# A change to a kernel

A Trainium2 kernel in Tile for eight cores. Each change is traced through the code before it is run; then its result is given, and at the end why.

## The inputs

From the reference program:

~~~python
D_MODEL = 1024
BATCH = 1
SEQ = 1024
DEPTH = 1
CHUNK = 64
D_MIX = D_MODEL
D_ATTN = D_MIX // 2
D_SSM = D_MIX - D_ATTN
HEAD_DIM = 64
N_Q_HEADS = D_ATTN // HEAD_DIM
N_KV_HEADS = 2
GQA_GROUP = N_Q_HEADS // N_KV_HEADS
D_KV = N_KV_HEADS * HEAD_DIM
WINDOW = 128
WINDOW_CHUNKS = WINDOW // CHUNK
SSM_GROUP_CH = 16
N_SSM_GROUPS = D_SSM // SSM_GROUP_CH
SSM_STATE = 64
D_IN_PROJ = D_ATTN + 2 * D_KV + D_SSM
D_FF = 2816
EPS = 1e-6
DT_MIN = 1e-3
DT_MAX = 1e-1
kernel_name = "hymba_swa_sink_s5_macaron"
~~~

The reference program's inputs, by name, type and shape, before any split over the cores:

~~~text
x: bfloat16 [1, 1024, 1024]
ff1_norm: bfloat16 [1, 1024]
ff1_w_gate: bfloat16 [1, 1024, 2816]
ff1_w_up: bfloat16 [1, 1024, 2816]
ff1_w_down: bfloat16 [1, 2816, 1024]
mix_norm: bfloat16 [1, 1024]
w_in: bfloat16 [1, 1024, 1280]
sink: bfloat16 [1, 8]
a_re: bfloat16 [1, 32, 64]
a_im: bfloat16 [1, 32, 64]
b_re: bfloat16 [1, 32, 64, 16]
b_im: bfloat16 [1, 32, 64, 16]
c_re: bfloat16 [1, 32, 16, 64]
c_im: bfloat16 [1, 32, 16, 64]
d_skip: bfloat16 [1, 512]
log_dt: bfloat16 [1, 32]
w_glu: bfloat16 [1, 512, 512]
b_glu: bfloat16 [1, 512]
attn_out_norm: bfloat16 [1, 512]
ssm_out_norm: bfloat16 [1, 512]
w_out: bfloat16 [1, 1024, 1024]
ff2_norm: bfloat16 [1, 1024]
ff2_w_gate: bfloat16 [1, 1024, 2816]
ff2_w_up: bfloat16 [1, 1024, 2816]
ff2_w_down: bfloat16 [1, 2816, 1024]
final_norm: bfloat16 [1024]
~~~

## The kernel

This version passes the check below. Parts that the changes do not touch are left out, as marked.

~~~python
import math
import numpy as np
import concourse.bass as bass
import concourse.tile as tile
from concourse import mybir
from concourse.kernels.custom_comms.operand import DstId, remote_transfer
from concourse.libnrt import (
    PhysicalAddress,
    TRN2_NUM_CORES_PER_NODE,
    get_dma_mask_from_physical,
    logical_to_physical_core_id,
)
F32 = mybir.dt.float32
BF16 = mybir.dt.bfloat16
ALU = mybir.AluOpType
ACT = mybir.ActivationFunctionType
AX = mybir.AxisListType
GROUPS = [list(range(8))]
EPS = 1e-6
D = 1024
KT = 8
NM = 11
DEPTH = 4
MAGIC = 12582912.0
TWO_PI = 6.2831845
NODE = TRN2_NUM_CORES_PER_NODE
SLOT_ALIKE = all(
# ... lines 28 to 30 left out
def exch(tc, cc, dsts, plan, incs, ns=1500):
    recv = cc[0].sems[cc[1]]
    cc[1] += 1
    cc = cc[0]
# ... lines 35 to 83 left out
def kernel(tc, ins, outs):
# ... lines 85 to 89 left out
    V, gp, sp, act = nc.vector, nc.gpsimd, nc.sync, nc.scalar
# ... lines 91 to 97 left out
    tau_np = np.tile(np.concatenate([np.arange(9), np.arange(7, -1, -1), np.arange(128)])[None].astype(np.float32), (128, 1))
# ... lines 99 to 102 left out
    c_flag = nc.inline_tensor(flag_np, name="c_flag")
    with ExitStack() as es:
        wp = es.enter_context(tc.tile_pool(name="wp", bufs=1))
        cp = es.enter_context(tc.tile_pool(name="cp", bufs=1))
        wk = es.enter_context(tc.tile_pool(name="wk", bufs=1))
        sg_pool = es.enter_context(tc.tile_pool(name="sgp", bufs=2))
        PS = bass.MemoryType.PSUM
        pg_ = es.enter_context(tc.tile_pool(name="pg", bufs=2, space=PS))
        pd_ = es.enter_context(tc.tile_pool(name="pd", bufs=2, space=PS))
        pm_ = es.enter_context(tc.tile_pool(name="pm", bufs=4, space=PS))
        def mbank(shape, dt=F32, name="mb"):
            return pm_.tile(shape, dt, tag="m", name=name)
        def dbank():
            return pd_.tile([128, 512], F32, tag="d", name="db")
        def pt2(name, shape, dt=F32):
            return wk.tile(shape, dt, name=name)
        HF = [slice(0, 64), slice(64, 128)]
        OWN, PRT = HF
        mhalf = cp.tile([128, 1], F32, name="mhalf")
        V.memset(mhalf[:], -0.5)
        warm = cp.tile([128, 1], F32, name="warm")
        def gain_bc(nm, src, ld, tag=None):
            t = cp.tile([128, D], BF16, name=nm, tag=tag or nm)
            ld(out=t[:], in_=src.partition_broadcast(128))
            return t
        def gain_half(nm, src, ld):
            t = cp.tile([128, 512], BF16, name=nm)
            for j in range(2):
                ld(out=t[HF[j], :], in_=src[j * 512:(j + 1) * 512].partition_broadcast(64))
            return t
        g1 = gain_bc("g1", ins["ff1_norm"][0], act.dma_start)
        cst = cp.tile([128, 913], BF16, name="cst")
        act.dma_start(out=cst[:], in_=c_cst[:])
        ident = cst[:, 0:128]
        TAU = cst[:, 640:785]
        pid_s = sp.partition_id()
        xin = [cp.tile([128, D], BF16, name="xin%d" % h) for h in range(2)]
        own_t = pid_s * 64
        prt_t = (pid_s // 2) * 128 + ((pid_s + 1) % 2) * 64
        def load_x(h):
            xh = ins["x"][0, 512 * h:512 * (h + 1), :]
            sp.dma_start(out=xin[h][OWN, :], in_=xh[bass.ds(own_t, 64), :])
            sp.dma_start(out=xin[h][PRT, :], in_=xh[bass.ds(prt_t, 64), :])
        xres = [cp.tile([128, 512], BF16, name="xres%d" % h) for h in range(2)]
        def load_xres(h):
            xh = ins["x"][0, 512 * h:512 * (h + 1), :]
            for j in range(2):
                sp.dma_start(out=xres[h][HF[j], :], in_=xh[bass.ds(own_t, 64), j * 512:(j + 1) * 512])
        stg = cp.tile([128, 83], BF16, name="stg")
        cl = cp.tile([32, 2, 128], BF16, name="cl")
        bglr = cp.tile([1, 512], BF16, name="bglr")
        flag = cp.tile([128, 1], F32, name="flag")
        def small_loads_a():
            act.dma_start(out=stg[:, 2:4], in_=ins["a_im"][0].rearrange("(q g) p -> (g p) q", g=2))
            for g in range(2):
                act.dma_start(out=stg[g * 64:(g + 1) * 64, 4:6], in_=ins["log_dt"][0].rearrange("(q g) -> g q", g=2)[g].partition_broadcast(64))
            act.dma_start(out=stg[:, 0:2], in_=ins["a_re"][0].rearrange("(q g) p -> (g p) q", g=2))
        def small_loads_c():
            for h in range(2):
                gp.dma_start(out=stg[h * 64:(h + 1) * 64, 70:71], in_=ins["d_skip"][0].rearrange("(c o) -> c o", o=1))
            gp.dma_start(out=stg[:, 71:75], in_=ins["attn_out_norm"][0].rearrange("(k p) -> p k", p=128))
            gp.dma_start(out=stg[:, 75:79], in_=ins["ssm_out_norm"][0].rearrange("(k p) -> p k", p=128))
            for e in range(2):
                gp.dma_start(out=stg[e * 64:(e + 1) * 64, 79:83], in_=ins["sink"][0].rearrange("(c e) -> e c", e=2)[e].partition_broadcast(64))
            gp.dma_start(out=bglr[:], in_=ins["b_glu"][:])
            pid_g = gp.partition_id()
            gp.dma_start(out=flag[:], in_=c_flag[bass.ds(pid_g, 1), :].partition_broadcast(128).rearrange("p a b -> p (a b)"))
        def small_loads_b():
            for k, nm in enumerate(("b_re", "b_im")):
                gp.dma_start(out=stg[:, 6 + 32 * k:38 + 32 * k].rearrange("p (q h) -> p q h", q=2), in_=ins[nm][0].rearrange("(q g) p h -> (g p) q h", g=2))
            for k, nm in enumerate(("c_re", "c_im")):
                for q in range(2):
                    gp.dma_start(out=cl[q * 16:(q + 1) * 16, k, :].rearrange("h (g p) -> h g p", g=2), in_=ins[nm][0, 2 * q:2 * q + 2].rearrange("g h p -> h g p"))
        flight = []
        def paced(out, in_):
            i = sp.dma_start(out=out, in_=in_)
            if len(flight) >= DEPTH:
                tc.add_manual_dep(
                    i.ins, flight[-DEPTH].ins.name,
                    mybir.DependencyInfo(mybir.DependencyClass.Sync, mybir.DependencyReason.DATA),
                    reason="loads in flight")
            flight.append(i)
        def load_gu(wgd, wud, mid=None):
            gs, us = [], []
            for i in range(6):
                w = 256 if i < 5 else 128
                g = wp.tile([128, KT, w], BF16, tag="ag%d" % i, name="wg%d" % i)
                u = wp.tile([128, KT, w], BF16, tag="au%d" % i, name="wu%d" % i)
                n = 2 if i < 5 else 1
                for t, d in ((g, wgd), (u, wud)):
                    v = d[0, :, i * 256:i * 256 + w].rearrange("(k p) f -> p k f", p=128)
                    for j in range(n):
                        ks = slice(j * KT // n, (j + 1) * KT // n)
                        paced(t[:, ks, :], v[:, ks, :])
                gs.append(g)
                us.append(u)
                if mid and i == 0:
                    mid()
            return gs, us
        def load_d(wdd):
            ds_ = []
            for i in range(6):
                n = 2 if i < 5 else 1
                t = wp.tile([128, n, D], BF16, tag="ad%d" % i, name="wd%d" % i)
                for j in range(n):
                    paced(t[:, j, :], wdd[0, (2 * i + j) * 128:(2 * i + j + 1) * 128, :])
                ds_.append(t)
            return ds_
        small_loads_a()
        load_x(0)
        f1g, f1u = load_gu(ins["ff1_w_gate"], ins["ff1_w_up"], lambda: load_x(1))
        for h in range(2):
            load_xres(h)
        f1d = load_d(ins["ff1_w_down"])
        gmix = gain_half("gmix", ins["mix_norm"][0], paced)
        w_in = wp.tile([128, KT, 1280], BF16, name="w_in")
        w_out = wp.tile([128, KT, D], BF16, name="w_out")
        w_glu = wp.tile([128, 4, 512], BF16, name="w_glu")
        def load_k(t, src, lo, hi, step):
            v = src[0, :, lo:hi].rearrange("(k p) f -> p k f", p=128)
            for k in range(0, t.shape[1], step):
                paced(t[:, k:k + step, lo:hi], v[:, k:k + step, :])
        load_k(w_in, ins["w_in"], 768, 1280, 2)
        load_k(w_in, ins["w_in"], 512, 768, 4)
        load_k(w_in, ins["w_in"], 0, 512, 2)
        load_k(w_glu, ins["w_glu"], 0, 512, 2)
        load_k(w_out, ins["w_out"], 0, D, 1)
        def load_f2():
            g2 = gain_half("g2", ins["ff2_norm"][0], paced)
            f2g, f2u = load_gu(ins["ff2_w_gate"], ins["ff2_w_up"])
            f2d = load_d(ins["ff2_w_down"])
            gf = gain_half("gf", ins["final_norm"][:], paced)
            return g2, f2g, f2u, f2d, gf
        ones = cp.tile([128, 1], BF16, name="ones")
        V.memset(ones[:], 1.0 / 512)
        onesr = cp.tile([1, 64], BF16, name="onesr")
        V.memset(onesr[:], 1.0)
        def rstd_of(ss, rows, eps, name):
            e = wk.tile([128, 1], F32, name=name + "_e")
            r = wk.tile([128, 1], F32, name=name + "_r")
            if len(ss) == 2:
                V.scalar_tensor_tensor(e[rows], ss[0], eps, ss[1], ALU.add, ALU.add)
            else:
                V.tensor_scalar(e[rows], ss[0], eps, None, ALU.add)
            gp.tensor_tensor(r[rows], e[rows], mhalf[rows], ALU.pow)
            return r
        def norm_scale(xt, rows, gbc, h, name, dve=False):
            ss = wk.tile([128, 2], F32, name=name + "_ss")
            xs = wk.tile([128, D], BF16, tag="xs%d" % h, name=name + "_xs")
            for i in range(2):
                sl = slice(i * 512, (i + 1) * 512)
                if dve:
                    V.scalar_tensor_tensor(xs[rows, sl], xt[rows, sl], 1.0 / D, xt[rows, sl], ALU.mult, ALU.mult, accum_out=ss[rows, i:i + 1])
                else:
                    act.activation(xs[rows, sl], xt[rows, sl], ACT.Square, scale=1.0 / 32, accum_out=ss[rows, i:i + 1])
            r = rstd_of([ss[rows, 0:1], ss[rows, 1:2]], rows, EPS, name)
            for i in range(2):
                sl = slice(i * 512, (i + 1) * 512)
                V.scalar_tensor_tensor(xs[rows, sl], xt[rows, sl], r[rows], gbc[rows, sl], ALU.mult, ALU.mult)
            return xs
        pairs = cp.tile([128, 128], F32, name="pairs")
        def norm_sq(xt, h, name):
            ss = wk.tile([128, 1], F32, name=name + "_ss")
            ys = wk.tile([128, 512], BF16, tag="ys%d" % h, name=name + "_ys")
            act.activation(ys[:], xt[:], ACT.Square, scale=1.0 / 32, accum_out=ss[:])
            return ss, ys
        def norm_r(n, name):
            pss = mbank([128, 1])
            nc.tensor.matmul(pss[:], pairs[:], n[0][:], start=True, stop=True)
            return rstd_of([pss[:]], slice(0, 128), EPS, name)
        def norm_y(n, xt, r, gh):
            V.scalar_tensor_tensor(n[1][:], xt[:], r[:], gh[:], ALU.mult, ALU.mult)
            return n[1]
        def norm_own(xt, gh, h, name):
            n = norm_sq(xt, h, name)
            return norm_y(n, xt, norm_r(n, name), gh)
        def transpose_own(ys, dst):
            pt = mbank([128, 4, 128], BF16)
            for a in range(4):
                nc.tensor.transpose(pt[:, a, :], ys[:, a * 128:(a + 1) * 128], ident)
            pv = pt[:].rearrange("p a (b t) -> p a b t", b=2)
            act.copy(dst[:, 0:2], pv[:, 0:2])
            V.tensor_copy(dst[:, 2:4], pv[:, 2:4])
        def transpose_rows(xs, rows, dst):
            n = rows.stop - rows.start
            for i in range(2):
                pt = mbank([128, 4, n], BF16)
                for k in range(4):
                    kt = i * 4 + k
                    nc.tensor.transpose(pt[:, k, :], xs[rows, kt * 128:(kt + 1) * 128], ident[rows, rows])
                if i == 0:
                    act.copy(dst[:, 0:4, :], pt[:])
                else:
                    V.tensor_copy(dst[:, 4:8, :], pt[:])
        def gu(gs, us, xv, hT, i):
            n = 2 if i < 5 else 1
            ps = pg_.tile([128, 2, 2, 128], F32, tag="g", name="ps")
            for b in range(n):
                for j, w in enumerate((gs, us)):
                    for kt in range(KT):
                        nc.tensor.matmul(ps[:, j, b, :], w[i][:, kt, b * 128:(b + 1) * 128], xv(kt), start=(kt == 0), stop=(kt == KT - 1))
            th = sg_pool.tile([128, 2, 128], F32, tag="th", name="th")
            act.activation(th[:, 0:n, :], ps[:, 0, 0:n, :], ACT.Tanh, scale=0.5)
            tm = sg_pool.tile([128, 2, 128], F32, tag="tm", name="tm")
            f2 = lambda ap: ap.rearrange("p b t -> p (b t)")
            V.scalar_tensor_tensor(f2(tm[:, 0:n, :]), f2(th[:, 0:n, :]), 1.0, f2(ps[:, 0, 0:n, :]), ALU.add, ALU.mult)
            V.tensor_tensor(hT[:, 2 * i:2 * i + n, :], tm[:, 0:n, :], ps[:, 1, 0:n, :], ALU.mult)
        X = [wk.tile([128, 512], F32, name="X%d" % h) for h in range(2)]
        T = [wk.tile([128, 512], F32, name="T%d" % h) for h in range(2)]
        def down_steps(ds_, hT, resid, h, snd):
            for j in range(2):
                sl = slice(j * 512, (j + 1) * 512)
                ps = dbank()
                for m in range(NM):
                    nc.tensor.matmul(ps[:], hT[:, m, :], ds_[m // 2][:, m % 2, sl], start=(m == 0), stop=(m == NM - 1))
                    if m == NM - 1:
                        act.copy(snd[PRT, sl], ps[PRT, :])
                        V.scalar_tensor_tensor(T[h][HF[j], :], ps[OWN, :], 0.25, resid[HF[j], :], ALU.mult, ALU.add)
                    yield
        def take(gen, n):
            for _ in range(n):
                next(gen, None)
        def new_snd(h, name):
            return wk.tile([128, D], BF16, tag="xs%d" % h, name=name + "snd")
        def down(ds_, hT, resid, h, snd):
            for _ in down_steps(ds_, hT, resid, h, snd):
                pass
        def swap(snd, h):
            rcv = RCV[h]
            exch(tc, CX[0], [rcv[:]], lambda r: [(r ^ 1, snd[PRT, j * 512:(j + 1) * 512], rcv[HF[j], :], 8) for j in range(2)], 16)
        def join(h):
            V.scalar_tensor_tensor(X[h][:], RCV[h][:], 0.25, T[h][:], ALU.mult, ALU.add)
        def f1_T(h, xs):
            xT = XTB[h][:].rearrange("p (k t) -> p k t", k=KT)
            transpose_rows(xs, slice(0, 128), xT)
            return xT
        def new_h(h):
            return wk.tile([128, NM, 128], BF16, tag="hT%d" % h, name="hT")
        khal = [wk.tile([128, 2, 64], BF16, name="khal%d" % h) for h in range(3)]
        vhal = [wk.tile([64, 128], BF16, name="vhal%d" % h) for h in range(3)]
        V.memset(khal[0][:], 0.0)
        V.memset(vhal[0][:], 0.0)
        RCV = [wk.tile([128, 512], BF16, name="rcv%d" % h) for h in range(2)]
        XTB = [wk.tile([128, D], BF16, name="xTb%d" % h) for h in range(2)]
        CX = [None]
        P = {}
        stf = wk.tile([128, 83], F32, name="stf")
        are, aim, ldt = stf[:, 0:2], stf[:, 2:4], stf[:, 4:6]
        def prep_a():
            V.tensor_copy(stf[:, 0:6], stg[:, 0:6])
            dt_ = pt2("dt_", [128, 2])
            nc.scalar.activation(dt_[:], ldt, ACT.Exp)
            adr = pt2("adr", [128, 2])
            adi = pt2("adi", [128, 2])
            V.tensor_tensor(adr[:], are, dt_[:], ALU.mult)
            V.tensor_tensor(adi[:], aim, dt_[:], ALU.mult)
            def frac(dst, src, shape, name):
                r = pt2(name + "_r", shape)
                V.tensor_scalar(r[:], src, MAGIC, MAGIC, ALU.add, ALU.subtract)
                V.tensor_tensor(dst, src, r[:], ALU.subtract)
            mag = pt2("mag", [128, 2, 17])
            for q in range(2):
                act.activation(mag[:, q, :], TAU[:, 0:17], ACT.Exp, scale=adr[:, q:q + 1])
            yield
            f1 = pt2("f1", [128, 2])
            tt = pt2("tt", [128, 2])
            V.tensor_scalar(tt[:], adi[:], 1.0 / (2 * math.pi), None, ALU.mult)
            frac(f1[:], tt[:], [128, 2], "fr1")
            f8 = pt2("f8", [128, 2])
            t8 = pt2("t8", [128, 2])
            V.tensor_scalar(t8[:], f1[:], 8.0, None, ALU.mult)
            frac(f8[:], t8[:], [128, 2], "fr8")
            NA = 17
            ang = wk.tile([128, 2, 2, 145], F32, tag="pr_", name="ang")
            for q in range(2):
                V.tensor_scalar(ang[:, 0, q, 0:NA], TAU[:, 0:NA], f1[:, q:q + 1], None, ALU.mult)
                V.tensor_scalar(ang[:, 0, q, NA:145], TAU[:, NA:145], f8[:, q:q + 1], None, ALU.mult)
            V.tensor_scalar(ang[:, 1], ang[:, 0], 0.25, None, ALU.add)
            fra = pt2("fra", [128, 2 * 290])
            angf = ang[:].rearrange("p a q t -> p (a q t)")
            frac(fra[:], angf, [128, 580], "fra")
            yield
            tri = pt2("tri", [128, 2, 2, 145])
            nc.scalar.activation(tri[:].rearrange("p a q t -> p (a q t)"), fra[:], ACT.Sin, scale=TWO_PI)
            Lr = pt2("Lr", [128, 2, NA])
            Li = pt2("Li", [128, 2, NA])
            V.tensor_tensor(Lr[:], mag[:], tri[:, 1, :, 0:NA], ALU.mult)
            V.tensor_tensor(Li[:], mag[:], tri[:, 0, :, 0:NA], ALU.mult)
            CO = tri[:, 1, :, NA:145]
            SI = tri[:, 0, :, NA:145]
            r8 = mag[:, :, 8]
            for q in range(2):
                V.tensor_scalar(rsc[:, :, q, 1:64], rsc[:, :, q, 1:64], mag[:, q, 8:9], None, ALU.add)
            P.update(Lr=Lr, Li=Li, CO=CO, SI=SI, r8=r8, rsc=rsc)
        VB = pt2("VB", [128, 2, 2, 4, 2, 64], BF16)
        CL = pt2("CL", [128, 2, 2, 9, 64], BF16)
        Kw = pt2("Kw", [128, 7, 2, 64], BF16)
        rsc = pt2("rsc", [128, 2, 2, 64])
        def prep_b():
            Lr, Li = P["Lr"], P["Li"]
            V.tensor_copy(stf[:, 6:70], stg[:, 6:70])
            bre = stf[:, 6:38].rearrange("p (q h) -> p q h", q=2)
            bim = stf[:, 38:70].rearrange("p (q h) -> p q h", q=2)
            dsk = stf[:, 70:71]
            P["ga"], P["gs"], P["sink"] = stf[:, 71:75], stf[:, 75:79], stf[:, 79:83]
            nr = pt2("nr", [128, 2])
            V.tensor_scalar(nr[:], Lr[:, :, 1], -1.0, None, ALU.add)
            ni = Li[:, :, 1]
            den = pt2("den", [128, 2])
            tq = [pt2("tq%d" % i, [128, 2]) for i in range(4)]
            V.tensor_tensor(den[:], are, are, ALU.mult)
            V.tensor_tensor(tq[0][:], aim, aim, ALU.mult)
            V.tensor_tensor(den[:], den[:], tq[0][:], ALU.add)
            V.reciprocal(den[:], den[:])
            wr = pt2("wr", [128, 2])
            wi = pt2("wi", [128, 2])
            V.tensor_tensor(tq[0][:], nr[:], are, ALU.mult)
            V.tensor_tensor(tq[1][:], ni, aim, ALU.mult)
            V.tensor_tensor(wr[:], tq[0][:], tq[1][:], ALU.add)
            V.tensor_tensor(wr[:], wr[:], den[:], ALU.mult)
            V.tensor_tensor(tq[2][:], ni, are, ALU.mult)
            V.tensor_tensor(tq[3][:], nr[:], aim, ALU.mult)
            V.tensor_tensor(wi[:], tq[2][:], tq[3][:], ALU.subtract)
            V.tensor_tensor(wi[:], wi[:], den[:], ALU.mult)
            def cmul(a_r, a_i, b_r, b_i, shape, name):
                ts = [wk.tile(shape, F32, tag="cm%d" % i, name=name + "t%d" % i) for i in range(4)]
                V.tensor_tensor(ts[0][:], a_r, b_r, ALU.mult)
                V.tensor_tensor(ts[1][:], a_i, b_i, ALU.mult)
                V.tensor_tensor(ts[2][:], a_r, b_i, ALU.mult)
                V.tensor_tensor(ts[3][:], a_i, b_r, ALU.mult)
                return ts
            Br = pt2("Br", [128, 2, 16])
            Bi = pt2("Bi", [128, 2, 16])
            wrb = wr[:].unsqueeze(2).broadcast_to([128, 2, 16])
            wib = wi[:].unsqueeze(2).broadcast_to([128, 2, 16])
            ts = cmul(wrb, wib, bre, bim, [128, 2, 16], "bb")
            V.tensor_tensor(Br[:], ts[0][:], ts[1][:], ALU.subtract)
            V.tensor_tensor(Bi[:], ts[2][:], ts[3][:], ALU.add)
            yield
            for q in range(2):
                lrb = Lr[:, q, 9:17].unsqueeze(2).broadcast_to([128, 8, 16])
                lib = Li[:, q, 9:17].unsqueeze(2).broadcast_to([128, 8, 16])
                brb = Br[:, q, :].unsqueeze(1).broadcast_to([128, 8, 16])
                bib = Bi[:, q, :].unsqueeze(1).broadcast_to([128, 8, 16])
                ts = cmul(lrb, lib, brb, bib, [128, 8, 16], "vb%d" % q)
                for g in range(2):
                    rs = slice(g * 64, (g + 1) * 64)
                    cs = slice((2 * q + g) * 16, (2 * q + g + 1) * 16)
                    tv = [t[rs].rearrange("p (jh jj) h -> p jj jh h", jh=2) for t in ts]
                    V.tensor_tensor(VB[rs, q, 0, :, :, cs], tv[0], tv[1], ALU.subtract)
                    V.tensor_tensor(VB[rs, q, 1, :, :, cs], tv[2], tv[3], ALU.add)
                yield
            BD = pt2("BD", [128, 2, 2, 2, 64], BF16)
            for k in range(2):
                V.tensor_copy(BD[:, :, :, k, :], VB[:, :, :, 3, 1, :])
            pc = mbank([128, 2, 32], BF16)
            for k in range(2):
                nc.tensor.transpose(pc[:, k, :], cl[:, k, :], ident[0:32, 0:32])
            Cc = pt2("Cc", [128, 2, 2, 16])
            V.tensor_copy(Cc[:].rearrange("p k q h -> p k (q h)"), pc[:])
            yield
            for q in range(2):
                lrb = Lr[:, q, 0:9].unsqueeze(2).broadcast_to([128, 9, 16])
                lib = Li[:, q, 0:9].unsqueeze(2).broadcast_to([128, 9, 16])
                crb = Cc[:, 0, q, :].unsqueeze(1).broadcast_to([128, 9, 16])
                cib = Cc[:, 1, q, :].unsqueeze(1).broadcast_to([128, 9, 16])
                ts = cmul(lrb, lib, crb, cib, [128, 9, 16], "cb%d" % q)
                for g in range(2):
                    rs = slice(g * 64, (g + 1) * 64)
                    cs = slice((2 * q + g) * 16, (2 * q + g + 1) * 16)
                    yield
                    V.tensor_scalar(ts[2][rs], ts[2][rs], -1.0, None, ALU.mult)
                    for p_, ia, ib in ((0, 0, 1), (1, 2, 3)):
                        V.tensor_tensor(CL[rs, q, p_, 0, cs], ts[ia][rs, 0, :], ts[ib][rs, 0, :], ALU.subtract)
                        cv = CL[rs, q, p_, 1:9, cs].rearrange("p (ii ih) h -> p ih ii h", ih=2)
                        ca = ts[ia][rs, 1:9, :].rearrange("p (ih ii) h -> p ih ii h", ih=2)
                        cb = ts[ib][rs, 1:9, :].rearrange("p (ih ii) h -> p ih ii h", ih=2)
                        V.tensor_tensor(cv, ca, cb, ALU.subtract)
            gp.tensor_copy(stf[:, 70:83], stg[:, 70:83])
            biast = [pt2("biast0", [128, 4, 128], BF16), cst[:, 128:640].rearrange("p (c k) -> p c k", c=4)]
            gp.tensor_scalar(biast[0][:, :, 0:64], biast[1][:, :, 0:64], flag[:], None, ALU.add)
            gp.tensor_copy(biast[0][:, :, 64:128], biast[1][:, :, 64:128])
            Vw = pt2("Vw", [128, 2, 2, 4, 128], BF16)
            P.update(Vw=Vw, Kw=Kw, CL=CL, bias=biast)
            yield "K"
            pvs = []
            for q in range(2):
                pv = mbank([128, 2, 4, 128], BF16)
                for pr in range(2):
                    for jj in range(4):
                        nc.tensor.transpose(pv[:, pr, jj, :], VB[:, q, pr, jj].rearrange("p a c -> p (a c)"), ident)
                pvs.append(pv)
            yield
            act.copy(Vw[:, 0], pvs[0][:])
            yield
# ... lines 498 to 515 left out
        for h in range(2):
            Ss.append(wk.tile([128, 2, 2, 65], BF16, name="S%d" % h))
            Zs.append(wk.tile([128, 2, 2, 64], F32, name="Z%d" % h))
        V.memset(Ss[0][:, :, :, 0:1], 0.0)
        def t_(name, h, shape, dt=BF16, rows=None):
            one = name in ("rA", "rB", "rR", "pr_", "pn", "pTs", "aT", "asq", "sT", "sF", "ssq", "thg")
            return wk.tile(shape, dt, name="%s%d" % (name, h), tag=name if one else "%s%d" % (name, h))
        M = [{"urcv": wk.tile([128, 8, 32], BF16, name="urcv%d" % h), "zb": wk.tile([128, 4, 64], BF16, name="zb%d" % h)} for h in range(2)]
        def m_n1(h):
            M[h]["n"] = norm_sq(X[h], h, "nm%d" % h)
        def m_n2(h):
            M[h]["r"] = norm_r(M[h]["n"], "nm%d" % h)
        def m_n3(h):
            M[h]["ys"] = norm_y(M[h]["n"], X[h], M[h]["r"], gmix)
        def m_t(h):
            W = M[h]
            xTm4 = t_("xTm", h, [128, 4, 2, 64])
            transpose_own(W["ys"], xTm4)
            W["xTm"] = lambda kt: xTm4[:, kt % 4, kt // 4, :]
        def m_u(h):
            W = M[h]
# ... lines 537 to 550 left out
        def s_u(h):
            ub = M[h]["ub"]
            urcv = M[h]["urcv"]
            exch(
                tc, CX[0], [urcv[:]],
                lambda r: [
                    (d, ub[d % 2 * 64:d % 2 * 64 + 64, d // 2, jh, :], urcv[jh * 64:jh * 64 + 64, r, :], 1)
                    for d in range(8) for jh in range(2)
                ], 16)
        def m_kv(h):
            W = M[h]
# ... lines 562 to 574 left out
        def s_kv(h):
            kown, vt = M[h]["kown"], M[h]["vt"]
            def halo(r):
                to = h if r < 7 else h + 1
                d = (r + 1) % 8
                return [(d, kown[:], khal[to][:], 4), (d, vt[64:128, :], vhal[to][:], 4)]
            if h == 0:
                exch(tc, CX[0], [khal[0][:], vhal[0][:], khal[1][:], vhal[1][:]], halo, 8)
            else:
                exch(tc, CX[0], [khal[1][:], vhal[1][:], khal[2][:], vhal[2][:]], halo, 8)
        def m_q(h):
            W = M[h]
            xTm = W["xTm"]
            pq = mbank([128, 4, 64])
            for c in range(4):
                for kt in range(KT):
                    nc.tensor.matmul(pq[:, c, :], w_in[:, kt, c * 128:(c + 1) * 128], xTm(kt), start=(kt == 0), stop=(kt == KT - 1))
            qT = t_("qT", h, [128, 4, 64])
            act.mul(qT[:], pq[:], 0.125)
            W["qT"] = qT
        def m_ssm(h):
            W = M[h]
            urcv = W["urcv"]
            U = urcv[:].rearrange("p r (k jj) -> p (r k) jj", jj=4)
# ... lines 599 to 608 left out
            A, B, R = t_("rA", h, tb, F32), t_("rB", h, tb, F32), t_("rR", h, tb, F32)
# ... lines 610 to 614 left out
        def m_scan(h):
            W = M[h]
            A, B, R, COb, SIb = (W[k] for k in ("A", "B", "R", "COb", "SIb"))
            S, Z = Ss[h], Zs[h]
            if h == 1:
                car = wk.tile([128, 2, 2], F32, name="car")
# ... lines 621 to 629 left out
        def m_conv(h):
            U, Kw = M[h]["U"], P["Kw"]
            py = mbank([128, 64, 4])
            M[h]["py"] = py
            for dd in (0, 1, 2, 3, -1, -2, -3):
                j0, j1 = max(0, -dd), min(4, 4 - dd)
                nc.tensor.matmul(py[:, :, j0 + dd:j1 + dd], Kw[:, dd + 3].rearrange("p a h -> p (a h)"), U[:, :, j0:j1], start=(dd == 0), stop=False)
        def m_y(h):
            W, CL, S = M[h], P["CL"], Ss[h]
# ... lines 639 to 650 left out
        def s_z(h):
            zf = M[h]["zs"][:].rearrange("p k a b -> p (k a b)")
            zb = M[h]["zb"]
            exch(
                tc, CX[0], [zb[:]],
                lambda r: [
                    (d, zf[:, d * 64:(d + 1) * 64], zb[r % 2 * 64:r % 2 * 64 + 64, r // 2, :], 2) for d in range(8)
                ], 16)
        def m_attn(h):
            W = M[h]
# ... lines 661 to 672 left out
            V.tensor_tensor(mx[:], nmx[:], P["sink"], ALU.max)
            ngm = t_("ngm", h, [128, 4], F32)
            V.tensor_scalar(ngm[:], mx[:], -1.0, None, ALU.mult)
            esk = t_("esk", h, [128, 4], F32)
            V.tensor_tensor(esk[:], P["sink"], mx[:], ALU.subtract)
            pr_ = t_("pr_", h, [128, 4, 128], F32)
            dsum = t_("dsum", h, [128, 4], F32)
            act.activation(esk[:], esk[:], ACT.Exp)
            for c in range(4):
                act.activation(pr_[:, c, :], sc[:, c, :], ACT.Exp, bias=ngm[:, c:c + 1], accum_out=dsum[:, c:c + 1])
            W.update(pr_=pr_, dsum=dsum, esk=esk)
        def m_attn_b(h):
            W = M[h]
            pr_, dsum, esk, vt = W["pr_"], W["dsum"], W["esk"], W["vt"]
            V.tensor_tensor(dsum[:], dsum[:], esk[:], ALU.add)
            V.reciprocal(dsum[:], dsum[:])
            pn = t_("pn", h, [128, 4, 128])
            V.tensor_tensor(pn[:], pr_[:], dsum[:].unsqueeze(2).broadcast_to([128, 4, 128]), ALU.mult)
            pT = mbank([128, 4, 128], BF16)
            for c in range(4):
                nc.tensor.transpose(pT[:, c, :], pn[:, c, :], ident)
            pTs = t_("pTs", h, [128, 4, 128])
            act.copy(pTs[:], pT[:])
            po = mbank([128, 4, 64])
            for kv in range(2):
                for e in range(2):
                    nc.tensor.matmul(po[e * 64:(e + 1) * 64, 2 * kv:2 * kv + 2, :], vt[:, kv * 64:(kv + 1) * 64], pTs[:, 2 * kv:2 * kv + 2, e * 64:(e + 1) * 64], start=True, stop=True)
            asq = t_("asq", h, [128, 4, 64])
            act.activation(asq[:], po[:], ACT.Square)
            aT = t_("aT", h, [128, 4, 64])
            V.tensor_tensor(aT[:], po[:], P["ga"].unsqueeze(2).broadcast_to([128, 4, 64]), ALU.mult)
            W.update(aT=aT, asq=asq)
        if True:
            def branch_r(sq, eps, name):
                pss = mbank([128, 1])
                for hf in HF:
                    for c in range(4):
                        nc.tensor.matmul(pss[hf, :], sq[:, c, :], ones[:], start=(c == 0), stop=(c == 3))
                return rstd_of([pss[:]], slice(0, 128), eps, name)
            def branch_mm(src, w0):
                ps = dbank()
                for j in range(2):
                    for c in range(4):
                        nc.tensor.matmul(ps[HF[j], :], src[:, c, :], w_out[:, w0 + c, j * 512:(j + 1) * 512], start=(c == 0), stop=(c == 3))
                return ps
            def branch_add(ps, r, base, dst):
                V.scalar_tensor_tensor(dst[:], ps[:], r[:], base[:], ALU.mult, ALU.add)
        def m_ao_r(h):
            M[h]["ra"] = branch_r(M[h]["asq"], EPS, "ra%d" % h)
        def m_ao_mm(h):
            M[h]["pa"] = branch_mm(M[h]["aT"], 0)
        def m_ao_add(h):
            branch_add(M[h]["pa"], M[h]["ra"], X[h], T[h])
        def m_glu(h):
            W = M[h]
            zb = W["zb"]
            pgl = mbank([128, 4, 64])
            for nt in range(4):
                nc.tensor.matmul(pgl[:, nt, :], bglr[:, nt * 128:(nt + 1) * 128], onesr[:], start=True, stop=False)
                for m in range(4):
                    nc.tensor.matmul(pgl[:, nt, :], w_glu[:, m, nt * 128:(nt + 1) * 128], zb[:, m, :], start=False, stop=(m == 3))
            W["pgl"] = pgl
        def m_glu_t(h):
            W = M[h]
# ... lines 737 to 747 left out
        def m_go_r(h):
            M[h]["rs"] = branch_r(M[h]["ssq"], 4 * EPS, "rs%d" % h)
        def m_go(h):
            branch_add(branch_mm(M[h]["sT"], 4), M[h]["rs"], T[h], X[h])
        def m_x2a(h):
            M[h]["n"] = norm_sq(X[h], h, "n2%d" % h)
        def m_x2b(h):
            M[h]["y2"] = norm_y(M[h]["n"], X[h], norm_r(M[h]["n"], "n2%d" % h), g2)
        def m_x2(h):
            xT2 = XTB[h][:].rearrange("p (s a b t) -> p s a b t", s=2, a=4, b=2)
            transpose_own(M[h]["y2"], xT2[:, 0])
            M[h]["xT2"] = xT2
        def s_x2(h):
            xT2 = M[h]["xT2"]
            exch(tc, CX[0], [xT2[:, 1]], lambda r: [(r ^ 1, xT2[:, 0], xT2[:, 1], 16)], 16)
        allo = [None]
        def final(h):
            M[h]["yo"] = norm_own(X[h], gf, h, "nf%d" % h)
        def s_final(h):
            al, yo = allo[0], M[h]["yo"]
            exch(tc, CX[0], [al[:, h]], lambda r: [(0, yo[:], al[:, h, r, :], 8)],
                 lambda r: 64 if r == 0 else 0)
        def store(h):
            with tc.If(pid_s == 0):
                for j in range(2):
                    ov = out[0, 512 * h:512 * (h + 1), j * 512:(j + 1) * 512].rearrange("(r t) d -> t r d", t=64)
                    sp.dma_start(out=ov, in_=allo[0][HF[j], h])
        ET = mybir.EngineType
        pb = prep_b()
        ca = ExitStack()
        recv_a = [t[:] for t in khal + vhal + XTB] + [RCV[h][:] for h in range(2)] + [M[h][n][:] for h in range(2) for n in ("urcv", "zb")]
        CX[0] = [ca.enter_context(tc.collective(replica_groups=GROUPS, shared_outs=recv_a, sems=10, stream="a")), 0]
        with tc.manual_schedule(engines={ET.PE, ET.Pool, ET.DVE, ET.Activation}):
            for t in (VB, CL, Kw, rsc):
                V.memset(t[:], 0.0)
            gp.tensor_copy(pairs[:], cst[:, 785:913])
            pa = prep_a()
            rows = slice(0, 128)
            xs0 = norm_scale(xin[0], rows, g1, 0, "n10", dve=True)
            small_loads_b()
            next(pa)
            xT0 = f1_T(0, xs0)
            v0 = lambda kt: xT0[:, kt, :]
            xs1 = norm_scale(xin[1], rows, g1, 1, "n11")
            small_loads_c()
            hA, hB = new_h(0), new_h(1)
            gu(f1g, f1u, v0, hA, 0)
            gu(f1g, f1u, v0, hA, 1)
            xT1 = f1_T(1, xs1)
            v1 = lambda kt: xT1[:, kt, :]
            next(pa)
            gu(f1g, f1u, v1, hB, 0)
            for _ in pa:
                pass
            gu(f1g, f1u, v1, hB, 1)
            next(pb)
            for i in range(2, 4):
                gu(f1g, f1u, v0, hA, i)
                next(pb)
                gu(f1g, f1u, v1, hB, i)
                next(pb)
            for i in range(4, 6):
                gu(f1g, f1u, v0, hA, i)
                next(pb)
            next(pb)
            assert next(pb) == "K"
            sA = new_snd(0, "f10")
            down(f1d, hA, xres[0], 0, sA)
        g2, f2g, f2u, f2d, gf = load_f2()
        xa, xb = [XTB[h][:].rearrange("p (s a b t) -> p s a b t", s=2, a=4, b=2) for h in range(2)]
        va = lambda kt: xa[:, :, kt % 4, kt // 4, :]
        vb = lambda kt: xb[:, :, kt % 4, kt // 4, :]
        def manual():
            return tc.manual_schedule(engines={ET.PE, ET.Pool, ET.DVE, ET.Activation})
        swap(sA, 0)
        sB = new_snd(1, "f11")
        dn = down_steps(f1d, hB, xres[1], 1, sB)
        with manual():
            gu(f1g, f1u, v1, hB, 4)
            gu(f1g, f1u, v1, hB, 5)
            next(pb)
            next(pb)
            join(0)
# ... lines 831 to 909 left out
        allo[0] = wp.tile([128, 2, 8, 512], BF16, tag="w_in", name="allo")
# ... lines 911 to 935 left out
~~~

## The check

Each version is built for the chip and then run in the instruction-level simulator with its race detector on. The run must end, and the outputs must be finite and agree with the reference within bounds. A version can fail by a data race, a semaphore race, a deadlock, NaN or inf, wrong values, a read of memory that it has not written, or a refusal by the build. The simulator fills memory that was never written with NaN and refuses most reads of bytes that still belong to an earlier tile. Tile gives a tile its slot at its first write; tiles of one tag take their slots in the order in which the code first writes them, while other ready work may be reordered; a deadlock over slots is found when the kernel is built. The race detector takes semaphore waits and drains, with what follows from them, as order. Queue order serves between TensorE's matmuls and transposes, except in the row-tile case below; on another engine it does not order a compute instruction's write after an earlier compute instruction's read, whatever the distance. It also counts as data races, when nothing orders them, two engines on one PSUM bank and 32-partition quadrant, reads included; two matmuls from different row tiles of one tiling mode into one bank and quadrant; and two Pool instructions in which different Q7 cores both read or both write the same 16 partitions, the cores being counted from each operand's start partition. A wait on an engine's compute instruction covers its earlier compute instructions. Most reads of SBUF or PSUM bytes last written under another tensor's name are refused, padding included.

## Change 1, to the kernel above

~~~diff
--- before.py
+++ after.py
@@ -120,7 +120,13 @@
         OWN, PRT = HF
         mhalf = cp.tile([128, 1], F32, name="mhalf")
         V.memset(mhalf[:], -0.5)
-        warm = cp.tile([128, 1], F32, name="warm")
+        wact = cp.tile([128, 1], F32, name="wact")
+        junk = cp.tile([128, 512], BF16, name="junk")
+        V.memset(junk[:], 0.0)
+        def warm(n):
+            ps = pg_.tile([128, 512], F32, tag="g", name="pw")
+            for _ in range(n):
+                nc.tensor.matmul(ps[:], junk[:, 0:128], junk[:], start=True, stop=True)
         def gain_bc(nm, src, ld, tag=None):
             t = cp.tile([128, D], BF16, name=nm, tag=tag or nm)
             ld(out=t[:], in_=src.partition_broadcast(128))
@@ -159,20 +165,19 @@
             act.dma_start(out=stg[:, 0:2], in_=ins["a_re"][0].rearrange("(q g) p -> (g p) q", g=2))
         def small_loads_c():
             for h in range(2):
-                gp.dma_start(out=stg[h * 64:(h + 1) * 64, 70:71], in_=ins["d_skip"][0].rearrange("(c o) -> c o", o=1))
-            gp.dma_start(out=stg[:, 71:75], in_=ins["attn_out_norm"][0].rearrange("(k p) -> p k", p=128))
-            gp.dma_start(out=stg[:, 75:79], in_=ins["ssm_out_norm"][0].rearrange("(k p) -> p k", p=128))
+                sp.dma_start(out=stg[h * 64:(h + 1) * 64, 70:71], in_=ins["d_skip"][0].rearrange("(c o) -> c o", o=1))
+            sp.dma_start(out=stg[:, 71:75], in_=ins["attn_out_norm"][0].rearrange("(k p) -> p k", p=128))
+            sp.dma_start(out=stg[:, 75:79], in_=ins["ssm_out_norm"][0].rearrange("(k p) -> p k", p=128))
             for e in range(2):
-                gp.dma_start(out=stg[e * 64:(e + 1) * 64, 79:83], in_=ins["sink"][0].rearrange("(c e) -> e c", e=2)[e].partition_broadcast(64))
-            gp.dma_start(out=bglr[:], in_=ins["b_glu"][:])
-            pid_g = gp.partition_id()
-            gp.dma_start(out=flag[:], in_=c_flag[bass.ds(pid_g, 1), :].partition_broadcast(128).rearrange("p a b -> p (a b)"))
+                sp.dma_start(out=stg[e * 64:(e + 1) * 64, 79:83], in_=ins["sink"][0].rearrange("(c e) -> e c", e=2)[e].partition_broadcast(64))
+            sp.dma_start(out=bglr[:], in_=ins["b_glu"][:])
+            sp.dma_start(out=flag[:], in_=c_flag[bass.ds(pid_s, 1), :].partition_broadcast(128).rearrange("p a b -> p (a b)"))
         def small_loads_b():
             for k, nm in enumerate(("b_re", "b_im")):
-                gp.dma_start(out=stg[:, 6 + 32 * k:38 + 32 * k].rearrange("p (q h) -> p q h", q=2), in_=ins[nm][0].rearrange("(q g) p h -> (g p) q h", g=2))
+                sp.dma_start(out=stg[:, 6 + 32 * k:38 + 32 * k].rearrange("p (q h) -> p q h", q=2), in_=ins[nm][0].rearrange("(q g) p h -> (g p) q h", g=2))
             for k, nm in enumerate(("c_re", "c_im")):
                 for q in range(2):
-                    gp.dma_start(out=cl[q * 16:(q + 1) * 16, k, :].rearrange("h (g p) -> h g p", g=2), in_=ins[nm][0, 2 * q:2 * q + 2].rearrange("g h p -> h g p"))
+                    sp.dma_start(out=cl[q * 16:(q + 1) * 16, k, :].rearrange("h (g p) -> h g p", g=2), in_=ins[nm][0, 2 * q:2 * q + 2].rearrange("g h p -> h g p"))
         flight = []
         def paced(out, in_):
             i = sp.dma_start(out=out, in_=in_)
@@ -182,7 +187,7 @@
                     mybir.DependencyInfo(mybir.DependencyClass.Sync, mybir.DependencyReason.DATA),
                     reason="loads in flight")
             flight.append(i)
-        def load_gu(wgd, wud, mid=None):
+        def load_gu(wgd, wud, mid=lambda: None, late=lambda: None):
             gs, us = [], []
             for i in range(6):
                 w = 256 if i < 5 else 128
@@ -190,14 +195,16 @@
                 u = wp.tile([128, KT, w], BF16, tag="au%d" % i, name="wu%d" % i)
                 n = 2 if i < 5 else 1
                 for t, d in ((g, wgd), (u, wud)):
+                    if i == 0 and t is u:
+                        mid()
                     v = d[0, :, i * 256:i * 256 + w].rearrange("(k p) f -> p k f", p=128)
                     for j in range(n):
                         ks = slice(j * KT // n, (j + 1) * KT // n)
                         paced(t[:, ks, :], v[:, ks, :])
+                if i == 1:
+                    late()
                 gs.append(g)
                 us.append(u)
-                if mid and i == 0:
-                    mid()
             return gs, us
         def load_d(wdd):
             ds_ = []
@@ -210,7 +217,7 @@
             return ds_
         small_loads_a()
         load_x(0)
-        f1g, f1u = load_gu(ins["ff1_w_gate"], ins["ff1_w_up"], lambda: load_x(1))
+        f1g, f1u = load_gu(ins["ff1_w_gate"], ins["ff1_w_up"], lambda: load_x(1), lambda: (small_loads_b(), small_loads_c()))
         for h in range(2):
             load_xres(h)
         f1d = load_d(ins["ff1_w_down"])
@@ -251,7 +258,7 @@
             xs = wk.tile([128, D], BF16, tag="xs%d" % h, name=name + "_xs")
             for i in range(2):
                 sl = slice(i * 512, (i + 1) * 512)
-                if dve:
+                if dve and i == 0:
                     V.scalar_tensor_tensor(xs[rows, sl], xt[rows, sl], 1.0 / D, xt[rows, sl], ALU.mult, ALU.mult, accum_out=ss[rows, i:i + 1])
                 else:
                     act.activation(xs[rows, sl], xt[rows, sl], ACT.Square, scale=1.0 / 32, accum_out=ss[rows, i:i + 1])
@@ -349,38 +356,39 @@
         stf = wk.tile([128, 83], F32, name="stf")
         are, aim, ldt = stf[:, 0:2], stf[:, 2:4], stf[:, 4:6]
         def prep_a():
-            V.tensor_copy(stf[:, 0:6], stg[:, 0:6])
+            gp.tensor_copy(stf[:, 0:6], stg[:, 0:6])
             dt_ = pt2("dt_", [128, 2])
             nc.scalar.activation(dt_[:], ldt, ACT.Exp)
             adr = pt2("adr", [128, 2])
             adi = pt2("adi", [128, 2])
-            V.tensor_tensor(adr[:], are, dt_[:], ALU.mult)
-            V.tensor_tensor(adi[:], aim, dt_[:], ALU.mult)
-            def frac(dst, src, shape, name):
+            gp.tensor_tensor(adi[:], aim, dt_[:], ALU.mult)
+            def frac(en, dst, src, shape, name):
                 r = pt2(name + "_r", shape)
-                V.tensor_scalar(r[:], src, MAGIC, MAGIC, ALU.add, ALU.subtract)
-                V.tensor_tensor(dst, src, r[:], ALU.subtract)
-            mag = pt2("mag", [128, 2, 17])
-            for q in range(2):
-                act.activation(mag[:, q, :], TAU[:, 0:17], ACT.Exp, scale=adr[:, q:q + 1])
-            yield
+                en.tensor_scalar(r[:], src, MAGIC, MAGIC, ALU.add, ALU.subtract)
+                en.tensor_tensor(dst, src, r[:], ALU.subtract)
             f1 = pt2("f1", [128, 2])
             tt = pt2("tt", [128, 2])
-            V.tensor_scalar(tt[:], adi[:], 1.0 / (2 * math.pi), None, ALU.mult)
-            frac(f1[:], tt[:], [128, 2], "fr1")
+            gp.tensor_scalar(tt[:], adi[:], 1.0 / (2 * math.pi), None, ALU.mult)
+            frac(gp, f1[:], tt[:], [128, 2], "fr1")
             f8 = pt2("f8", [128, 2])
             t8 = pt2("t8", [128, 2])
-            V.tensor_scalar(t8[:], f1[:], 8.0, None, ALU.mult)
-            frac(f8[:], t8[:], [128, 2], "fr8")
+            gp.tensor_scalar(t8[:], f1[:], 8.0, None, ALU.mult)
+            frac(gp, f8[:], t8[:], [128, 2], "fr8")
+            gp.tensor_tensor(adr[:], are, dt_[:], ALU.mult)
+            yield
             NA = 17
             ang = wk.tile([128, 2, 2, 145], F32, tag="pr_", name="ang")
             for q in range(2):
                 V.tensor_scalar(ang[:, 0, q, 0:NA], TAU[:, 0:NA], f1[:, q:q + 1], None, ALU.mult)
                 V.tensor_scalar(ang[:, 0, q, NA:145], TAU[:, NA:145], f8[:, q:q + 1], None, ALU.mult)
             V.tensor_scalar(ang[:, 1], ang[:, 0], 0.25, None, ALU.add)
+            yield
+            mag = pt2("mag", [128, 2, 17])
+            for q in range(2):
+                act.activation(mag[:, q, :], TAU[:, 0:17], ACT.Exp, scale=adr[:, q:q + 1])
             fra = pt2("fra", [128, 2 * 290])
             angf = ang[:].rearrange("p a q t -> p (a q t)")
-            frac(fra[:], angf, [128, 580], "fra")
+            frac(V, fra[:], angf, [128, 580], "fra")
             yield
             tri = pt2("tri", [128, 2, 2, 145])
             nc.scalar.activation(tri[:].rearrange("p a q t -> p (a q t)"), fra[:], ACT.Sin, scale=TWO_PI)
@@ -400,51 +408,51 @@
         rsc = pt2("rsc", [128, 2, 2, 64])
         def prep_b():
             Lr, Li = P["Lr"], P["Li"]
-            V.tensor_copy(stf[:, 6:70], stg[:, 6:70])
+            gp.tensor_copy(stf[:, 6:70], stg[:, 6:70])
             bre = stf[:, 6:38].rearrange("p (q h) -> p q h", q=2)
             bim = stf[:, 38:70].rearrange("p (q h) -> p q h", q=2)
             dsk = stf[:, 70:71]
             P["ga"], P["gs"], P["sink"] = stf[:, 71:75], stf[:, 75:79], stf[:, 79:83]
             nr = pt2("nr", [128, 2])
-            V.tensor_scalar(nr[:], Lr[:, :, 1], -1.0, None, ALU.add)
+            gp.tensor_scalar(nr[:], Lr[:, :, 1], -1.0, None, ALU.add)
             ni = Li[:, :, 1]
             den = pt2("den", [128, 2])
             tq = [pt2("tq%d" % i, [128, 2]) for i in range(4)]
-            V.tensor_tensor(den[:], are, are, ALU.mult)
-            V.tensor_tensor(tq[0][:], aim, aim, ALU.mult)
-            V.tensor_tensor(den[:], den[:], tq[0][:], ALU.add)
-            V.reciprocal(den[:], den[:])
+            gp.tensor_tensor(den[:], are, are, ALU.mult)
+            gp.tensor_tensor(tq[0][:], aim, aim, ALU.mult)
+            gp.tensor_tensor(den[:], den[:], tq[0][:], ALU.add)
             wr = pt2("wr", [128, 2])
             wi = pt2("wi", [128, 2])
-            V.tensor_tensor(tq[0][:], nr[:], are, ALU.mult)
-            V.tensor_tensor(tq[1][:], ni, aim, ALU.mult)
-            V.tensor_tensor(wr[:], tq[0][:], tq[1][:], ALU.add)
-            V.tensor_tensor(wr[:], wr[:], den[:], ALU.mult)
-            V.tensor_tensor(tq[2][:], ni, are, ALU.mult)
-            V.tensor_tensor(tq[3][:], nr[:], aim, ALU.mult)
-            V.tensor_tensor(wi[:], tq[2][:], tq[3][:], ALU.subtract)
-            V.tensor_tensor(wi[:], wi[:], den[:], ALU.mult)
-            def cmul(a_r, a_i, b_r, b_i, shape, name):
-                ts = [wk.tile(shape, F32, tag="cm%d" % i, name=name + "t%d" % i) for i in range(4)]
-                V.tensor_tensor(ts[0][:], a_r, b_r, ALU.mult)
-                V.tensor_tensor(ts[1][:], a_i, b_i, ALU.mult)
-                V.tensor_tensor(ts[2][:], a_r, b_i, ALU.mult)
-                V.tensor_tensor(ts[3][:], a_i, b_r, ALU.mult)
+            gp.tensor_tensor(tq[0][:], nr[:], are, ALU.mult)
+            gp.tensor_tensor(tq[1][:], ni, aim, ALU.mult)
+            gp.tensor_tensor(wr[:], tq[0][:], tq[1][:], ALU.add)
+            gp.tensor_tensor(wr[:], wr[:], den[:], ALU.divide)
+            gp.tensor_tensor(tq[2][:], ni, are, ALU.mult)
+            gp.tensor_tensor(tq[3][:], nr[:], aim, ALU.mult)
+            gp.tensor_tensor(wi[:], tq[2][:], tq[3][:], ALU.subtract)
+            gp.tensor_tensor(wi[:], wi[:], den[:], ALU.divide)
+            def cmul(en, a_r, a_i, b_r, b_i, shape, name):
+                ts = [wk.tile(shape, F32, tag="cm%s%d" % ("v" if en is V else "p", i), name=name + "t%d" % i) for i in range(4)]
+                en.tensor_tensor(ts[0][:], a_r, b_r, ALU.mult)
+                en.tensor_tensor(ts[1][:], a_i, b_i, ALU.mult)
+                en.tensor_tensor(ts[2][:], a_r, b_i, ALU.mult)
+                en.tensor_tensor(ts[3][:], a_i, b_r, ALU.mult)
                 return ts
             Br = pt2("Br", [128, 2, 16])
             Bi = pt2("Bi", [128, 2, 16])
             wrb = wr[:].unsqueeze(2).broadcast_to([128, 2, 16])
             wib = wi[:].unsqueeze(2).broadcast_to([128, 2, 16])
-            ts = cmul(wrb, wib, bre, bim, [128, 2, 16], "bb")
-            V.tensor_tensor(Br[:], ts[0][:], ts[1][:], ALU.subtract)
-            V.tensor_tensor(Bi[:], ts[2][:], ts[3][:], ALU.add)
+            ts = cmul(gp, wrb, wib, bre, bim, [128, 2, 16], "bb")
+            gp.tensor_tensor(Br[:], ts[0][:], ts[1][:], ALU.subtract)
+            gp.tensor_tensor(Bi[:], ts[2][:], ts[3][:], ALU.add)
             yield
             for q in range(2):
                 lrb = Lr[:, q, 9:17].unsqueeze(2).broadcast_to([128, 8, 16])
                 lib = Li[:, q, 9:17].unsqueeze(2).broadcast_to([128, 8, 16])
                 brb = Br[:, q, :].unsqueeze(1).broadcast_to([128, 8, 16])
                 bib = Bi[:, q, :].unsqueeze(1).broadcast_to([128, 8, 16])
-                ts = cmul(lrb, lib, brb, bib, [128, 8, 16], "vb%d" % q)
+                ts = cmul(V, lrb, lib, brb, bib, [128, 8, 16], "vb%d" % q)
+                yield
                 for g in range(2):
                     rs = slice(g * 64, (g + 1) * 64)
                     cs = slice((2 * q + g) * 16, (2 * q + g + 1) * 16)
@@ -466,18 +474,17 @@
                 lib = Li[:, q, 0:9].unsqueeze(2).broadcast_to([128, 9, 16])
                 crb = Cc[:, 0, q, :].unsqueeze(1).broadcast_to([128, 9, 16])
                 cib = Cc[:, 1, q, :].unsqueeze(1).broadcast_to([128, 9, 16])
-                ts = cmul(lrb, lib, crb, cib, [128, 9, 16], "cb%d" % q)
+                ts = cmul(gp, lrb, lib, crb, cib, [128, 9, 16], "cb%d" % q)
                 for g in range(2):
                     rs = slice(g * 64, (g + 1) * 64)
                     cs = slice((2 * q + g) * 16, (2 * q + g + 1) * 16)
-                    yield
-                    V.tensor_scalar(ts[2][rs], ts[2][rs], -1.0, None, ALU.mult)
+                    gp.tensor_scalar(ts[2][rs], ts[2][rs], -1.0, None, ALU.mult)
                     for p_, ia, ib in ((0, 0, 1), (1, 2, 3)):
-                        V.tensor_tensor(CL[rs, q, p_, 0, cs], ts[ia][rs, 0, :], ts[ib][rs, 0, :], ALU.subtract)
+                        gp.tensor_tensor(CL[rs, q, p_, 0, cs], ts[ia][rs, 0, :], ts[ib][rs, 0, :], ALU.subtract)
                         cv = CL[rs, q, p_, 1:9, cs].rearrange("p (ii ih) h -> p ih ii h", ih=2)
                         ca = ts[ia][rs, 1:9, :].rearrange("p (ih ii) h -> p ih ii h", ih=2)
                         cb = ts[ib][rs, 1:9, :].rearrange("p (ih ii) h -> p ih ii h", ih=2)
-                        V.tensor_tensor(cv, ca, cb, ALU.subtract)
+                        gp.tensor_tensor(cv, ca, cb, ALU.subtract)
             gp.tensor_copy(stf[:, 70:83], stg[:, 70:83])
             biast = [pt2("biast0", [128, 4, 128], BF16), cst[:, 128:640].rearrange("p (c k) -> p c k", c=4)]
             gp.tensor_scalar(biast[0][:, :, 0:64], biast[1][:, :, 0:64], flag[:], None, ALU.add)
@@ -688,11 +695,13 @@
             V.reciprocal(dsum[:], dsum[:])
             pn = t_("pn", h, [128, 4, 128])
             V.tensor_tensor(pn[:], pr_[:], dsum[:].unsqueeze(2).broadcast_to([128, 4, 128]), ALU.mult)
+            warm(3)
             pT = mbank([128, 4, 128], BF16)
             for c in range(4):
                 nc.tensor.transpose(pT[:, c, :], pn[:, c, :], ident)
             pTs = t_("pTs", h, [128, 4, 128])
             act.copy(pTs[:], pT[:])
+            warm(2)
             po = mbank([128, 4, 64])
             for kv in range(2):
                 for e in range(2):
@@ -783,34 +792,33 @@
             gp.tensor_copy(pairs[:], cst[:, 785:913])
             pa = prep_a()
             rows = slice(0, 128)
+            act.activation(wact[:], mhalf[:], ACT.Exp)
+            warm(22)
             xs0 = norm_scale(xin[0], rows, g1, 0, "n10", dve=True)
-            small_loads_b()
+            next(pa)
             next(pa)
             xT0 = f1_T(0, xs0)
             v0 = lambda kt: xT0[:, kt, :]
+            warm(4)
+            next(pa)
             xs1 = norm_scale(xin[1], rows, g1, 1, "n11")
-            small_loads_c()
             hA, hB = new_h(0), new_h(1)
+            for _ in pa:
+                pass
             gu(f1g, f1u, v0, hA, 0)
-            gu(f1g, f1u, v0, hA, 1)
             xT1 = f1_T(1, xs1)
             v1 = lambda kt: xT1[:, kt, :]
-            next(pa)
             gu(f1g, f1u, v1, hB, 0)
-            for _ in pa:
-                pass
-            gu(f1g, f1u, v1, hB, 1)
             next(pb)
-            for i in range(2, 4):
+            for i in range(1, 4):
                 gu(f1g, f1u, v0, hA, i)
-                next(pb)
+                if i > 1:
+                    next(pb)
                 gu(f1g, f1u, v1, hB, i)
                 next(pb)
-            for i in range(4, 6):
-                gu(f1g, f1u, v0, hA, i)
-                next(pb)
+            gu(f1g, f1u, v0, hA, 4)
             next(pb)
-            assert next(pb) == "K"
+            gu(f1g, f1u, v0, hA, 5)
             sA = new_snd(0, "f10")
             down(f1d, hA, xres[0], 0, sA)
         g2, f2g, f2u, f2d, gf = load_f2()
~~~

### Trace

1. Hunks in order.
 - `warm` changes from a [128,1] tile to a function that takes a `pg_` tile of tag "g" and runs n matmuls of `junk` into it. `wact` (4 bytes) and `junk` (1024 bytes per partition) are new in `cp`.
 - `small_loads_b` and `small_loads_c` move from the Pool queue to the SP queue, and `pid_s` replaces `pid_g`.
 - `load_gu` calls `mid` between the two i=0 tiles and `late` after i=1.
 - `norm_scale` squares its second half on ScalarE.
 - `prep_a`: small operations go to Pool, and there are three yields where there were two.
 - `prep_b`: the coefficient work goes to Pool, `reciprocal` becomes `ALU.divide`, and tags cm0–3 split into cmv0–3 and cmp0–3. Yields move. The `CL` work runs on Pool, in halves `rs`.
 - `m_attn_b`: `warm(3)` and `warm(2)` are added.
 - The main sequence is reordered, and the assertion on "K" goes.

2. Does `warm` overfill PSUM? Pools pg 2, pd 2 and pm 4 make 8 banks. The `pw` tile is 512 × 4 = 2048 bytes, one bank, the same as `ps` [128,2,2,128]. The operands are bf16 in SBUF and the output is fp32 with 512 columns, which is legal. `V.memset(junk[:], 0.0)` writes all of `junk` before any matmul. Every matmul has `start=True` and the same row tile, so TensorE queue order serves.

3. Can the extra "g" tiles deadlock? A gu tile is read only by its own Tanh and two DVE operations, all emitted inside that `gu`. A later `pw` waits for operations earlier in the code, and a `pw` tile is released by its own matmuls. With PE, Pool, DVE and Activation in code order, no wait points forward. The next gu reads only columns that it wrote itself (i=5 reads b=0 only), so no `pw` bytes are read under another name.

4. Do the moved loads reach their readers? `late` runs in the first `load_gu`, before `prep_b` is started. `stg`, `cl`, `bglr`, `flag`, `c_flag` and `pid_s` all exist by then. Columns 6:70, 70:83 and `cl` are written in code order before `gp.tensor_copy(stf[:, 6:70], ...)`, the transposes of `cl`, and the 70:83 copy. The Trainium skill's DMA page allows casts only on the GpSimd queue. Other norms and `a_re` already load into BF16 on SP or ACT; `flag` is F32 and its source dtype is built in left-out lines, so it is not judged. `load_f2` uses the empty defaults.

5. Yield counts. `prep_a` yields after `adr`, after `ang` and after `fra`: three `next(pa)`, then the `for` drains it. Between them, `mag` is written before `Lr` reads it and `f1` before `ang` reads it.
 `prep_b` yields: 1 Bi, 2 cmul q0, 3 q0 end, 4 cmul q1, 5 q1 end, 6 Cc, 7 "K". The calls are one, then i=1 gives one (2), i=2 gives two (4), i=3 gives two (6), and after gu 4 one (7). So "K" is consumed at the same point in the generator and the later two `next(pb)` still do the `pv` transposes and the copy. `Lr` is in `P` before the first `next(pb)`, because the pa loop ends first.

6. Values. `wr/den` equals `wr * reciprocal(den)`. `norm_scale` gives (x/32)² = x²/1024 on both engines. `ts` tags: `bb` uses cmp at [128,2,16], and `cb` uses cmp at 9×16×4 = 576 bytes. cmv is 512 bytes. Space grows by 4×512 + 1024 = 3072 bytes; the total cannot be formed with the branch tiles left out.

7. Which Pool operations now start off partition 0? Printed Pool operations in the earlier code use `[:]` or `rows` = slice(0,128). New are `gp.tensor_scalar(ts[2][rs], ts[2][rs], ...)` and the `CL[rs, ...]` subtractions. For g=1, `rs` is 64:128. With cores counted from each operand's start partition, partitions 64–79 belong to core 0 there, while a 128-partition operand gives them to core 4. The check counts two unordered Pool instructions in which different cores both read, or both write, the same 16 partitions. Is every such pair ordered?

8. Entry to g=1, q=0. The full-width `cmul` writes ts[0..3]. The g=0 subtraction with ia, ib = 2, 3 reads ts[3], the last `cmul` result, so it needs a wait on that instruction, which covers the earlier ones. The g=1 instructions follow that wait, so this entry is ordered.

9. Exit from g=1, q=0. Name the four subtractions A, B (p_=0, reading ts[0], ts[1]) and C, D (p_=1, reading ts[2], ts[3]). Next on Pool is `cmul` for q=1, whose first product writes the new cmp0 tile. Its slot is freed by B, the last reader of ts[0]. It reads Lr and Cc, which C and D do not write. No shared tile makes it wait for C or D; only the third product, writing cmp2, does for that reason. So, unless something else orders them, the first two products read and write partitions 64–127 through cores 4–7 while C and D may be reading and writing those partitions through cores 0–3.

10. Exit from g=1, q=1. After the last D comes `gp.tensor_copy(stf[:, 70:83], stg[:, 70:83])`, full width. Its data come from SP loads and its columns are touched by none of A–D. It reads and writes partitions 64–127 on cores 4–7 with no data dependency on C or D. The Trainium skill's GPSIMD page says that a core starts N+1 as soon as its share of N is done, and that consecutive Pool instructions are no barrier. Queue order therefore closes neither place. Tile tracks data dependencies through tile accesses, and these tiles are disjoint, so no data dependency gives a wait.

11. Remaining: the DVE half writes of `VB` stay on DVE. `BD` copies follow them through tracked dependencies. `stf[:, 70:83]` readers come later.

12. Weighing. PSUM, yields, loads and values hold on the printed lines. The likely fault is the mix of half-height and full-height Pool instructions in the `CL` loop, which no data dependency orders at the end of q=0 and again at the end of q=1. It does not depend on the schedule, since Pool runs in code order here. What remains uncertain is whether the builder adds a wait of its own between such instructions. The forecast is a data race on Pool.

Verdict before the run: it fails with a data race (chance of passing: 30 in 100).

### Result

The version was refused by the build.

~~~text
AssertionError: tensor_tensor on nc.gpsimd: divide with in0 dt.float32, in1 dt.float32 and out dt.float32 has no Pool-engine datapath: with a floating-point out the Pool engine runs only pow, or add, subtract and mult on floating-point inputs (neuron-cc: NCC_IBIR766 "the Pool engine only supports pow/add/subtract/mult for float TensorTensor", or NCC_IXCG966 / NCC_IXCG083 when in0 is a 32- or 64-bit integer); use nc.vector.tensor_tensor
~~~

## Trying a fix

The message refuses a `tensor_tensor` on `nc.gpsimd` whose operation is divide with in0, in1 and out all float32. With a floating-point output the Pool engine runs only pow, add, subtract and mult. Change 1 moved the coefficient work of `prep_b` to Pool, dropped `V.reciprocal(den[:], den[:])` and wrote `ALU.divide` in the updates of `wr` and `wi`. Both lines use F32 tiles; the `wr` line comes first, and the `wi` line would be refused next. A repair has to supply 1/den and multiply by it: the reciprocal returns to VectorE, once for both, and all products stay on Pool. Steps 9 and 10 may hold too: perhaps nothing orders the last half-height `CL` subtractions before the full-height Pool work. A full-height memset of the spent `ts[3]` waits for its last reader on each pass.

~~~diff
--- before.py
+++ after.py
@@ -422,4 +422,5 @@
             gp.tensor_tensor(tq[0][:], aim, aim, ALU.mult)
             gp.tensor_tensor(den[:], den[:], tq[0][:], ALU.add)
+            V.reciprocal(den[:], den[:])
             wr = pt2("wr", [128, 2])
             wi = pt2("wi", [128, 2])
@@ -427,9 +428,9 @@
             gp.tensor_tensor(tq[1][:], ni, aim, ALU.mult)
             gp.tensor_tensor(wr[:], tq[0][:], tq[1][:], ALU.add)
-            gp.tensor_tensor(wr[:], wr[:], den[:], ALU.divide)
+            gp.tensor_tensor(wr[:], wr[:], den[:], ALU.mult)
             gp.tensor_tensor(tq[2][:], ni, are, ALU.mult)
             gp.tensor_tensor(tq[3][:], nr[:], aim, ALU.mult)
             gp.tensor_tensor(wi[:], tq[2][:], tq[3][:], ALU.subtract)
-            gp.tensor_tensor(wi[:], wi[:], den[:], ALU.divide)
+            gp.tensor_tensor(wi[:], wi[:], den[:], ALU.mult)
             def cmul(en, a_r, a_i, b_r, b_i, shape, name):
                 ts = [wk.tile(shape, F32, tag="cm%s%d" % ("v" if en is V else "p", i), name=name + "t%d" % i) for i in range(4)]
@@ -486,4 +487,5 @@
                         cb = ts[ib][rs, 1:9, :].rearrange("p (ih ii) h -> p ih ii h", ih=2)
                         gp.tensor_tensor(cv, ca, cb, ALU.subtract)
+                gp.memset(ts[3][:], 0.0)
             gp.tensor_copy(stf[:, 70:83], stg[:, 70:83])
             biast = [pt2("biast0", [128, 4, 128], BF16), cst[:, 128:640].rearrange("p (c k) -> p c k", c=4)]
~~~

No divide remains on Pool, and the values return to the earlier reciprocal and product. The exchange Pool, VectorE, Pool over `den` follows code order, so it adds no cycle. The memset overwrites what the last g=1 subtraction reads; its wait covers the earlier halves, and later Pool work queues behind it. No tile is added. The risks left are the space total, which cannot be formed, and Pool operations in left-out lines. Passing is more likely than not. Chance of passing: 70 in 100.

The patched version was refused by the build.

~~~text
ValueError: Not enough space for pool "sgp" with 4 kb per partition, max_allocated=0 in MemoryType.SB. There was 3.71875 kb per partition left
Pool allocated at kernel.py:108
~~~

### A second try, on top of the first

The run shows the divide refusal gone; a fault that it hid now appears. The build refuses the space: pool "sgp" needs 4 kb per partition, the `th` and `tm` tags at two buffers of 1024 bytes each, and 3.71875 kb is left. That is 288 bytes short. The first patch added no tile. Step 6 counted what change 1 adds, 4×512 bytes for the split cm tags and 1024 for `junk`, together 3072, but could form no total. The split keeps the VectorE and Pool products apart and has to stay. `junk` need not be as wide as the bank: with 256 columns it takes 512 bytes, and two matmuls of 256 columns cover the same 512 columns of `ps`. The 512 bytes saved exceed the 288 missing.

~~~diff
--- before.py
+++ after.py
@@ -122,10 +122,11 @@
         V.memset(mhalf[:], -0.5)
         wact = cp.tile([128, 1], F32, name="wact")
-        junk = cp.tile([128, 512], BF16, name="junk")
+        junk = cp.tile([128, 256], BF16, name="junk")
         V.memset(junk[:], 0.0)
         def warm(n):
             ps = pg_.tile([128, 512], F32, tag="g", name="pw")
             for _ in range(n):
-                nc.tensor.matmul(ps[:], junk[:, 0:128], junk[:], start=True, stop=True)
+                for j in range(2):
+                    nc.tensor.matmul(ps[:, j * 256:(j + 1) * 256], junk[:, 0:128], junk[:], start=True, stop=True)
         def gain_bc(nm, src, ld, tag=None):
             t = cp.tile([128, D], BF16, name=nm, tag=tag or nm)
~~~

About 4.219 kb is then left for the 4 kb of "sgp", so the pool fits unless a left-out line opens another one in SBUF. The matmuls keep one row tile and one bank, and no one reads their output, so a cleared bit does no harm. The race detector has not yet run: the half-height and full-height Pool mix may rest on the memset's wait, and left-out Pool work is unseen. Passing is more likely than not. Chance of passing: 69 in 100.

The patched version passed the check.

The run confirms that no refusal and no reported race remains; the patched version was not run on a chip. The second patch cures the space fault and gives up nothing more of the change: the same columns are filled by twice as many, narrower matmuls. The first patch gave up one step of it: the reciprocal returns to VectorE. That the split "has to stay" was too strong: with shared tags the next tile's first write would only wait for the last use of the earlier tile, and no run tried it. The memset may add more order than needed, and "nothing orders" is not proven: Tile generates waits that no line prints.

## Why change 1 failed

Two rules decide the case. By the first message, a Pool `tensor_tensor` with a floating-point output runs only pow, add, subtract and mult. Before the change the reciprocal and the products with it stood on `V`, which that rule does not bind. By the second, every pool must fit into what the others leave of a partition; before the change, the cm tags were not doubled and `junk` did not exist.

On a chip. The build refuses this version, so no program exists and nothing reaches a chip.

The trace in hindsight. Step 6 went wrong: "`wr/den` equals `wr * reciprocal(den)`" tested the algebra and never whether Pool can divide. Step 1 had even listed "`reciprocal` becomes `ALU.divide`". The printed code gave a warning: in the printed lines of the kernel before the change, the only Pool `tensor_tensor` operation is `ALU.pow` in `rstd_of`, and no printed line used `divide`. Step 12 repeated the error when it said that the values hold, and the verdict named the wrong failure.

Step 6 counted the growth and left the total open, rightly, since it rests on left-out tiles; yet step 12 did not list the space among what remains uncertain. The second run showed that this fault was there, behind the first.

Steps 7 to 10 forecast a Pool race at the half-height `CL` subtractions. The build refused the change before any race detection, so its failure does not bear out that forecast. The patched version passes with a memset on Pool at those places, and no run shows that the memset was needed. So the race of steps 9 and 10 is not confirmed.

To carry over. When a change puts float arithmetic on Pool, check each ALU operation against what Pool's `tensor_tensor` accepts (pow, add, subtract, mult for a float output) before checking its algebra; and count a space total that cannot be formed as an open risk.
